# A change to a kernel

A Trainium2 kernel in Tile. Each change is traced through the code before it is run; then its result is given, and at the end why.

## The inputs

From the reference program:

~~~python
D_MODEL = 1024
BATCH = 1
SEQ = 1024
DEPTH = 1
DEC_BATCH = 8
DEC_SEQ = 1
PAST_LEN = 8192
PAGE_SIZE = 128
D_MIX = D_MODEL
N_MIXERS = 4
GROUP_W = D_MIX // N_MIXERS
HEADS_PER_MIXER = 4
HEAD_DIM = GROUP_W // HEADS_PER_MIXER
IN_WIDTH = 8 * GROUP_W
CONV_A_WIDTH = 31
CONV_D_WIDTH = 3
POOL_WINDOWS = (2, 4, 8, 16)
POOL_BUF = max(POOL_WINDOWS) - 1
CHUNK = 128
D_FF = -(-8 * D_MODEL // (3 * 256)) * 256
N_MOD = 6
RMS_EPS = 1e-6
LN_EPS = 1e-5
kernel_name = 'hymba_conv_pool_gmlp_shortconv_decoder'
_first_inputs = setup_inputs
_narrow_inputs = setup_inputs
~~~

The reference program's inputs, by name, type and shape:

~~~text
x_prompt: float32 [1, 1024, 1024]
x_sample: float32 [8, 1, 1024]
c_prompt: float32 [1, 1024]
c_sample: float32 [8, 1024]
state_conv_a: float32 [1, 8, 30, 256]
state_pool_b: float32 [1, 8, 15, 256]
state_conv_d: float32 [1, 8, 2, 256]
w_ada: float32 [1, 1024, 6144]
b_ada: float32 [1, 6144]
g_pre_mix: float32 [1, 1024]
g_post_mix: float32 [1, 1024]
w_in: float32 [1, 1024, 2048]
conv_a_w: float32 [1, 31, 256]
conv_a_b: float32 [1, 256]
ln_a_g: float32 [1, 256]
ln_a_b: float32 [1, 256]
pool_w: float32 [1, 4, 64, 64]
pool_scale: float32 [1, 256]
ln_c_g: float32 [1, 256]
ln_c_b: float32 [1, 256]
sgu_w: float32 [1, 4, 128, 128]
sgu_b: float32 [1, 4, 128]
conv_d_w: float32 [1, 3, 256]
w_out: float32 [1, 1024, 1024]
g_pre_ffn: float32 [1, 1024]
g_post_ffn: float32 [1, 1024]
w_gate: float32 [1, 1024, 2816]
w_up: float32 [1, 1024, 2816]
w_down: float32 [1, 2816, 1024]
~~~

## The kernel

This version passes the check below. Parts that the changes do not touch are left out, as marked.

~~~python
import numpy as np
import concourse.bacc as bacc
import concourse.bass as bass
import concourse.tile as tile
from concourse import mybir
from concourse.bass_utils import run_bass_kernel_spmd
F32 = mybir.dt.float32
F32R = mybir.dt.float32r
I32 = mybir.dt.int32
AF = mybir.ActivationFunctionType
ALU = mybir.AluOpType
P = 128
D = 1024
KD = 8
SEQ = 1024
ND = 8
T = SEQ + ND
GW = 256
DFF = 2816
W = 344
NC = 3
NT = DFF // P
KH = NT // 2
CW = (256, 256, 260, 260)
CO = (0, 256, 512, 772)
CP = (256, 256, 260, 252)
CM = 260
G0 = 512
ORDER_GU = ("P1", "P6", "P5", "P7", "P2", "P3", "P4")
ORDER_DN = ("P1", "P6", "P7", "P4", "P5", "P3", "P2")
NP = 3
NX = 10
RMS_EPS = 1e-6
LN_EPS = 1e-5
VB, VGPRE, VGPOST, VGFFN, VGPF = 0, 48, 56, 64, 72
VCAW, VCAB, VLAG, VLAB, VPS, VCDW, VINVW, VEPS, VW00, VB0 = 80, 142, 144, 146, 148, 150, 156, 158, 159, 161
NV = 163
IN_ORDER = [2, 0, 3, 1]
def build(nc, tc, a, o, dr):
    from contextlib import ExitStack
    ctx = ExitStack()
    with ctx:
        const = ctx.enter_context(tc.tile_pool(name="const", bufs=1))
        big = ctx.enter_context(tc.tile_pool(name="big", bufs=1))
        sm = ctx.enter_context(tc.tile_pool(name="sm", bufs=2))
        pp = ctx.enter_context(tc.tile_pool(name="pp", bufs=1, space=bass.MemoryType.PSUM))
        def psum():
            return pp.tile([P, 512], F32, tag="ps", name="ps", bufs=6)
        def psum_two():
            return pp.tile([P, 1024], F32, tag="pc", name="pc", bufs=1)
        def psum_eight():
            two = psum_two()
            return [psum() for _ in range(3)] + [two[:, :512]] + [psum() for _ in range(3)] + [two[:, 512:]]
        tagof, keep, rings = {}, [], {}
        def bt(shape, dt, tag, name):
            t = big.tile(shape, dt, tag=tag, name=name)
            tagof[id(t)] = tag
            keep.append(t)
            return t
        def ring(nm, n=3):
            i = rings.get(nm, 0)
            rings[nm] = (i + 1) % n
            return f"{nm}{i}"
        free = []
        wrs = ["wr0", "wr1", "wr2"]
        def slot(shape, name, dt=F32):
            return bt(shape, dt, free.pop(0), name)
        def drop(*tiles):
            for t in tiles:
                free.append(tagof.pop(id(t)))
        def load(shape, src, name, tag=None):
            t = const.tile(shape, F32, name=name, tag=tag or name)
            nc.sync.dma_start(out=t, in_=src)
            return t
        sides = []
        def step():
            for g in list(sides):
                if next(g, "end") == "end":
                    sides.remove(g)
        def drain(g):
            if g in sides:
                sides.remove(g)
            for _ in g:
                pass
        def put(dst, src, n=2):
            def g():
                for _ in range(n):
                    yield
                nc.sync.dma_start(out=dst, in_=src)
            sides.append(g())
        cs = sm.tile([P, KD, 32], F32, tag="tmp", name="cs", bufs=4)
        nc.sync.dma_start(out=cs, in_=a["c"])
        xk = [big.tile([P, T], F32, tag=f"y{k}", name=f"x{k}") for k in range(KD)]
        def x_load(k, part):
            if part == 0:
                nc.sync.dma_start(out=xk[k][:, 0:2 * W], in_=a["xa"][k])
            else:
                nc.sync.dma_start(out=xk[k][:, 2 * W:T], in_=a["xb"][k])
        vec = load([P, NV], a["vec"], "vec")
        ident = load([P, P], a["ident"], "ident")
        ones = const.tile([P, P], F32, name="ones")
        nc.vector.memset(ones, 1.0)
        def v(i, n=1):
            return vec[:, i:i + n]
        def fetch(src, kt, n):
            raw = bt([P, kt, n], F32, wrs.pop(0), "wr")
            nc.sync.dma_start(out=raw, in_=src)
            return raw
        def split(raw, kt, n, hi=None, lo=None, lo_eng=None):
            if hi is None:
                hi = bt([P, kt, n], F32R, ring("wh"), "wh")
                lo = bt([P, kt, n], F32R, ring("wl"), "wl")
            nc.scalar.copy(out=hi, in_=raw)
            (lo_eng or nc.gpsimd).tensor_tensor(out=lo, in0=raw, in1=hi.bitcast(F32), op=ALU.subtract)
            wrs.append(tagof.pop(id(raw)))
            return hi, lo
# ... lines 117 to 119 left out
        def add_weights(src, kt=KD, n=P, tags=None, lo_eng=None):
            stream.append((src, kt, n, tags, lo_eng))
        def w_fetch():
            if stream:
                e = stream.pop(0)
                inflight.append((fetch(*e[:3]), e))
        def w_split():
            if not inflight:
                w_fetch()
            raw, (src, kt, n, tags, lo_eng) = inflight.pop(0)
            hi = lo = None
            if tags is not None:
                hi = bt([P, kt, n], F32R, tags[0], "whx")
                lo = bt([P, kt, n], F32R, tags[1], "wlx")
            ready.append(split(raw, kt, n, hi, lo, lo_eng))
        def w_next():
            if inflight or stream:
                w_split()
            w_fetch()
        def w_take():
            if not ready:
                w_next()
            return ready.pop(0)
        def mm3(out, w, x, start, stop, more=False):
            (wh, wl), (xh, xl) = w, x
            nc.tensor.matmul(out, wh, xh, start=start, stop=False, skip_group_check=more)
            nc.tensor.matmul(out, wh, xl, start=False, stop=False, skip_group_check=more)
            nc.tensor.matmul(out, wl, xh, start=False, stop=stop, skip_group_check=more)
        def cols(c):
            return slice(W * c, W * c + W)
        def npc(c):
            return W if c < 2 else W - ND
        DS = slice(W - ND, W)
        sig = sm.tile([P, KD, 32], F32, tag="tmp", name="csig", bufs=4)
        nc.scalar.activation(out=sig, in_=cs, func=AF.Sigmoid)
        csil = const.tile([P, KD, 32], F32, tag="q3", name="csil")
        nc.vector.tensor_tensor(out=csil, in0=cs, in1=sig, op=ALU.mult)
        mod = const.tile([P, 8, 4, 9], F32, name="mod")
        sh1t = const.tile([P, KD, NX], F32, name="sh1t")
        sel = const.tile([P, 32], F32, name="sel")
        nc.vector.tensor_reduce(out=sel, in_=ident.rearrange("p (j i) -> p i j", i=32), axis=mybir.AxisListType.X, op=ALU.add)
        gmul = {}
        for nm in ("g1", "gt1", "g2", "gt2"):
            gmul[nm] = const.tile([P, KD, 9], F32, name=nm)
        first_pieces = {}
        def ada_first_fetch(k, what):
            j = 2 * k + what
            t = first_pieces[k, what] = big.tile([P, KD, P], F32, tag=("t0", "t1", "t2", "t3", "y8", "y9")[j % 6], name="adas")
            nc.sync.dma_start(out=t, in_=a["wada1"][j])
        def ada_first(k, what):
            piece = first_pieces.pop((k, what))
            acc = psum()
            for kk in range(2):
                for g in range(4):
                    nc.tensor.matmul(acc[32 * g:32 * g + 32, :P], csil[:, 2 * g + kk, :], piece[:, 2 * g + kk, :], start=(kk == 0), stop=(kk == 1))
            st = sm.tile([P, P], F32, tag="ada", name="ada", bufs=1)
            nc.scalar.copy(out=st, in_=acc[:, :P])
            yield
            tp = acc[:, 256:288]
            nc.tensor.matmul(tp, st, sel, start=True, stop=True)
            b = v(VB + 4 * (k // 2) + k % 2 + (0 if what else 2))
            if what:
                nc.vector.tensor_scalar(out=sh1t[:, k], in0=tp[:, :NX], scalar1=b, scalar2=None, op0=ALU.add)
            else:
                t = sm.tile([P, 9], F32, tag="nt", name="nt")
                nc.vector.tensor_scalar(out=t, in0=tp[:, :9], scalar1=b, scalar2=1.0, op0=ALU.add, op1=ALU.add)
                nc.vector.tensor_scalar(out=gmul["g1"][:, k], in0=t, scalar1=v(VGPRE + k), scalar2=None, op0=ALU.mult)
        def ada_fetch(s, q):
            t = bt([P, 2, 4, P], F32, wrs.pop(0), "wr")
            nc.sync.dma_start(out=t, in_=a["wada"][s, q])
            return t
        def ada_mm(acc, q, piece):
            for kk in range(2):
                k = 2 * q + kk
                for g in range(4):
                    nc.tensor.matmul(acc[32 * g:32 * g + 32, :P], csil[:, k, :], piece[:, kk, g, :], start=(k == 0), stop=(k == KD - 1))
        def ada_evac(acc, eng):
            st = sm.tile([P, P], F32, tag="ada", name="ada", bufs=1)
            (eng.copy if eng is nc.scalar else eng.tensor_copy)(out=st, in_=acc[:, :P])
            return st
        def ada_turn(st):
            tp = psum()
            nc.tensor.transpose(tp[:, :P], st, ident)
            return tp
        def ada_finish(s, st, tp=None):
            tp = tp or ada_turn(st)
            tv = tp[:, :P].rearrange("p (g r) -> p g r", g=4)[:, :, 0:9]
            nc.vector.tensor_tensor(out=mod[:, s], in0=tv, in1=v(VB + 16 + 4 * s, 4)[:, :, None].to_broadcast([P, 4, 9]), op=ALU.add)
            t = s
            nc.gpsimd.tensor_scalar(out=gmul["gt1"][:, t], in0=mod[:, s, 0], scalar1=v(VGPOST + t), scalar2=None, op0=ALU.mult)
            nc.gpsimd.tensor_scalar(out=gmul["g2"][:, t], in0=mod[:, s, 2], scalar1=1.0, scalar2=v(VGFFN + t),
                                    op0=ALU.add, op1=ALU.mult)
            nc.gpsimd.tensor_scalar(out=gmul["gt2"][:, t], in0=mod[:, s, 3], scalar1=v(VGPF + t), scalar2=None, op0=ALU.mult)
        def ada_rest():
            cur = ada_fetch(0, 0)
            st = None
            for s in range(8):
                for q in range(4):
# ... lines 218 to 222 left out
                    if (s, q) != (7, 3):
                        cur = ada_fetch(s + (q + 1) // 4, (q + 1) % 4)
                    if q == 0 and st is not None:
                        ada_finish(s - 1, st)
                st = ada_evac(acc, nc.scalar)
            yield
            ada_finish(7, st)
        def sh1(k):
            return sh1t[:, k]
        def sh2(k):
            return mod[:, k, 1]
        def newton(vv, y, t, p, out):
            nc.vector.tensor_scalar(out=t.bitcast(I32), in0=vv.bitcast(I32), scalar1=1, scalar2=None, op0=ALU.logical_shift_right)
            nc.vector.tensor_scalar(out=y.bitcast(I32), in0=t.bitcast(I32), scalar1=-1.0, scalar2=float(0x5F3759DF),
                                    op0=ALU.mult, op1=ALU.add)
            nc.vector.tensor_tensor(out=t, in0=y, in1=y, op=ALU.mult)
            nc.vector.tensor_tensor(out=t, in0=vv, in1=t, op=ALU.mult)
            nc.vector.tensor_scalar(out=p, in0=t, scalar1=0.375, scalar2=-1.25, op0=ALU.mult, op1=ALU.add)
            nc.vector.tensor_tensor(out=t, in0=p, in1=t, op=ALU.mult)
            nc.vector.scalar_tensor_tensor(out=y, in0=t, scalar=1.875, in1=y, op0=ALU.add, op1=ALU.mult)
            newton_step(vv, y, t, out)
        def newton_step(vv, y, t, out):
            nc.vector.tensor_tensor(out=t, in0=y, in1=y, op=ALU.mult)
            nc.vector.scalar_tensor_tensor(out=t, in0=vv, scalar=-0.5, in1=t, op0=ALU.mult, op1=ALU.mult)
            nc.vector.scalar_tensor_tensor(out=out, in0=t, scalar=1.5, in1=y, op0=ALU.add, op1=ALU.mult)
        def small_rsqrt(src, n, out, scale, eps):
            m = src.shape[0]
            vv = sm.tile([P, 9], F32, tag="nv", name="nv")[:m, :n]
            y = sm.tile([P, 9], F32, tag="ny", name="ny")[:m, :n]
            t = sm.tile([P, 9], F32, tag="nt", name="nt")[:m, :n]
            p = sm.tile([P, 9], F32, tag="np", name="np")[:m, :n]
            nc.vector.tensor_scalar(out=vv, in0=src, scalar1=scale, scalar2=eps, op0=ALU.mult, op1=ALU.add)
            newton(vv, y, t, p, out)
        def compact_r(S, n, out):
            nb = -(-n // P)
            offs = [min(P * b, n - P) for b in range(nb)]
            m9 = sm.tile([P, 9], F32, tag="ns", name="ns")
            for b0 in range(0, nb, 4):
                ps = psum()
                bs = range(b0, min(b0 + 4, nb))
                for b in bs:
                    nc.tensor.matmul(ps[:, P * (b - b0):P * (b - b0) + P], S[:, offs[b]:offs[b] + P], ones, start=True, stop=True)
                nc.vector.tensor_copy(out=m9[:, b0:b0 + len(bs)], in_=ps[:, :P * len(bs)].rearrange("p (b j) -> p b j", j=P)[:, :, 0])
            yield
            r9 = sm.tile([P, 9], F32, tag="nr", name="nr")
            small_rsqrt(m9[:, :nb], nb, r9[:, :nb], 1.0 / D, RMS_EPS)
            yield
            for b0 in range(0, nb, 4):
                ps = psum()
                w0 = 0
                for b in range(b0, min(b0 + 4, nb)):
                    dg = sm.tile([P, P], F32, tag="nrm", name="dg", bufs=4)
                    nc.vector.tensor_scalar(out=dg, in0=ident, scalar1=r9[:, b:b + 1], scalar2=None, op0=ALU.mult)
                    skip = P * b - offs[b]
                    nc.tensor.matmul(ps[:, w0:w0 + P - skip], ones, dg[:, skip:], start=True, stop=True)
                    w0 += P - skip
                out(ps, P * b0, w0)
# ... lines 280 to 282 left out
        def w0_fetch(k):
            w0[k] = fetch(a["w_first"][k], 1, 4 * P)
        def w0_split(k):
            raw = w0[k]
            t = w0[k] = big.tile([P, 2, 4 * P], F32R, tag=W0TAGS[k], name="w0")
            nc.scalar.copy(out=t[:, 0], in_=raw[:, 0])
            nc.gpsimd.tensor_tensor(out=t[:, 1], in0=raw[:, 0], in1=t[:, 0].bitcast(F32), op=ALU.subtract)
            wrs.append(tagof.pop(id(raw)))
        def first_w(j):
            return lambda k: (w0[k][:, 0, P * j:P * j + P], w0[k][:, 1, P * j:P * j + P])
        for j, n in enumerate(IN_ORDER):
            w_in[n] = first_w(j)
        def tile_w(w):
            return lambda k: (w[0][:, k], w[1][:, k])
        hh = [big.tile([P, T], F32R, tag=f"h{k}", name=f"hh{k}") for k in range(KD)]
        hl = [big.tile([P, T], F32R, tag=f"h{8 + k}", name=f"hl{k}") for k in range(KD)]
        yt = {}
        G1 = gmul["g1"]
        Sx = big.tile([P, 2 * W], F32, tag="y13", name="Sx")
        Sx2 = sm.tile([P, W], F32, tag="tmp", name="Sx2", bufs=4)
        rx = sm.tile([P, 2 * W], F32, tag="nw", name="rx", bufs=1)
        rx2 = const.tile([P, W], F32, tag="p3", name="rx2")
        hd = const.tile([P, KD, ND], F32, name="hd")
        LO, EXTRA, HI2 = slice(0, 2 * W), slice(2 * W, 2 * W + NX), slice(2 * W, T)
        NP2 = W - ND
        def x_square(k, S, cl, sq, eng):
            if k == 0:
                nc.scalar.activation(out=S, in_=xk[k][:, cl], func=AF.Square)
            else:
                nc.scalar.activation(out=sq, in_=xk[k][:, cl], func=AF.Square)
                eng.tensor_tensor(out=S, in0=S, in1=sq, op=ALU.add)
        def x_stat(k):
            x_square(k, Sx, LO, big.tile([P, 2 * W], F32, tag=f"y{10 + k % 2}", name="sqx"), nc.vector)
        def x_stat2(k):
            x_square(k, Sx2, slice(2 * W, T), sm.tile([P, W], F32, tag="tmp", name="sqx", bufs=4), nc.gpsimd)
        def rx_out(dst):
            return lambda ps, t0, n: nc.scalar.copy(out=dst[:, t0:t0 + n], in_=ps[:, :n])
        def gained(k, src, dst):
            nc.scalar.mul(out=hh[k][:, dst], in_=xk[k][:, src], mul=G1[:, k, 0:1])
            nc.vector.scalar_tensor_tensor(out=hl[k][:, dst], in0=xk[k][:, src], scalar=G1[:, k, 0:1], in1=hh[k][:, dst].bitcast(F32),
                                           op0=ALU.mult, op1=ALU.subtract)
        def parts(src, k, dst, eng):
            eng.tensor_copy(out=hh[k][:, dst], in_=src)
            eng.tensor_tensor(out=hl[k][:, dst], in0=src, in1=hh[k][:, dst].bitcast(F32), op=ALU.subtract)
        def gained2(k):
            gained(k, slice(2 * W, SEQ), slice(2 * W, SEQ))
            parts(hd[:, k], k, slice(SEQ, T), nc.gpsimd)
        def scaled(k, cl, r, eng):
            x = xk[k][:, cl]
            if eng is nc.vector:
                eng.scalar_tensor_tensor(out=x, in0=x, scalar=G1[:, k, 0:1], in1=r, op0=ALU.mult, op1=ALU.mult)
            else:
                eng.tensor_tensor(out=x, in0=x, in1=r, op=ALU.mult)
                nc.scalar.activation(out=x, in_=x, func=AF.Identity, scale=G1[:, k, 0:1], bias=sh1(k)[:, 0:1])
        def shifted(k, cl, eng):
            x, hi, lo = xk[k][:, cl], hh[k][:, cl], hl[k][:, cl]
            if eng is nc.vector:
                nc.scalar.activation(out=hi, in_=x, func=AF.Identity, bias=sh1(k)[:, 0:1])
                nc.vector.scalar_tensor_tensor(out=lo, in0=x, scalar=sh1(k)[:, 0:1], in1=hi.bitcast(F32), op0=ALU.add, op1=ALU.subtract)
            else:
                nc.scalar.copy(out=hi, in_=x)
                nc.vector.tensor_tensor(out=lo, in0=x, in1=hi.bitcast(F32), op=ALU.subtract)
        def eng_of(k):
            return nc.vector if k % 2 else nc.gpsimd
        for j in range(2):
            add_weights(a["w_v"][j], 4, GW, tags=(f"y{8 + 2 * j}", f"y{9 + 2 * j}"))
        for n in (6, 7, 4, 5, 12, 14, 13, 15, 10, 11):
            add_weights(a["w_in"][n])
        for n in range(KD):
            add_weights(a["w_out"][n], tags=(f"h{2 * n - 2}", f"h{2 * n - 1}") if n > 1 else None, lo_eng=nc.gpsimd if n % 2 else nc.vector)
        accs = [(n, 0) for n in (2, 3, 0)] + [(n, 1) for n in (2, 3, 0, 1)]
        first = {}
        def hx(k, c):
            return hh[k][:, cols(c)], hl[k][:, cols(c)]
        def gx(k, c):
            sl = (slice(0, W), slice(W, 2 * W + NX), HI2)[c]
            return hh[k][:, sl], hl[k][:, sl]
        def gw(c):
            return W + NX if c == 1 else W
        def start_loads(k):
            x_load(k, 0)
            w0_fetch(k)
            ada_first_fetch(k, 0)
            ada_first_fetch(k, 1)
            if k >= 4:
                x_load(2 * k - 8, 1)
                x_load(2 * k - 7, 1)
        nc.sync.dma_start(out=hd, in_=a["xd"])
        for k in range(3):
            start_loads(k)
        w0_split(0)
        g = ada_first(0, 0)
        next(g)
        next(g, None)
        gained(0, slice(0, W), slice(0, W))
        gained(0, slice(W, 2 * W), slice(W, 2 * W))
        start_loads(3)
        x_stat(0)
        g = ada_first(0, 1)
        two = psum_two()
        for key, bank in zip(accs, [psum() for _ in range(5)] + [two[:, :512], two[:, 512:]]):
            first[key] = bank
        for k in range(KD):
            for j, (n, c) in enumerate(accs):
                if k == 0 and j == 1:
                    next(g)
                if k == 0 and j == 3:
                    next(g, None)
                    parts(sh1t[:, 0], 0, EXTRA, nc.gpsimd)
                mm3(first[n, c][:, :gw(c)], w_in[n](k), gx(k, c), k == 0, k == KD - 1)
                if k < KD - 1:
                    if j == 0:
                        w0_split(k + 1)
                        if k + 4 < KD:
                            start_loads(k + 4)
                        if k in (5, 6):
                            w_fetch()
                    if j == (3 if k == 0 else 0):
                        g = ada_first(k + 1, 0)
                        next(g)
                    if j == (4 if k == 0 else 2):
                        next(g, None)
                        gained(k + 1, LO, LO)
                    if j == 4:
                        x_stat(k + 1)
                        g = ada_first(k + 1, 1)
                        next(g)
                    if j == 6:
                        next(g, None)
                        parts(sh1t[:, k + 1], k + 1, EXTRA, nc.gpsimd)
                if k == 6 and j > 3:
                    x_stat2(j - 4)
                if k == 7:
                    if j == 0:
                        for q in range(3, KD):
                            x_stat2(q)
                        comp = compact_r(Sx, 2 * W, rx_out(rx))
                        next(comp)
                        next(comp)
                        nc.gpsimd.tensor_tensor(out=hd, in0=hd, in1=G1[:, :, 1:9], op=ALU.mult)
                    if j == 3:
                        for q in range(4):
                            gained2(q)
                    if j == 5:
                        next(comp, None)
                        for q in range(4, KD - 1):
                            gained2(q)
        gained2(KD - 1)
        sgut = load([P, 4, P], a["sgut"], "sgut", "p0")
        sgub = load([P, 2, P], a["sgub"], "sgub", "q0")
        lnc = load([P, 2, GW], a["lnc"], "lnc", "p2")
        lncg, lncb = lnc[:, 0], lnc[:, 1]
        poolw = load([P, 2, P], a["poolw"], "poolw", "q1")
        icnt = load([P, 2, 16], a["icnt"], "icnt")
        sta = load([P, 2, ND, 31], a["sta"], "sta", "p1")
        stb = load([P, 2, ND, 16], a["stb"], "stb", "q2")
        std = load([P, 2, ND, 3], a["std"], "std")
        nc.gpsimd.affine_select(out=sgut, in_=sgut, pattern=[[0, 4], [1, P]], compare_op=ALU.is_ge, fill=0.0, base=0,
                                channel_multiplier=-1)
        def ytiles(k, th, tl):
            yt[k] = (bt([P, 2, G0], F32R, th, f"ya{k}"), bt([P, 2, T - G0], F32R, tl, f"yb{k}"))
        def y_parts(k, t0, t1):
            for g, (b0, b1) in enumerate(((0, G0), (G0, T))):
                s0, s1 = max(t0, b0), min(t1, b1)
                if s0 < s1:
                    yield yt[k][g][:, 0, s0 - b0:s1 - b0], yt[k][g][:, 1, s0 - b0:s1 - b0], slice(s0 - t0, s1 - t0)
        def y_split(k, src, tk, lo_eng=None):
            for hi, lo, s in y_parts(k, tk.start, tk.stop):
                nc.scalar.copy(out=hi, in_=src[:, s])
                (lo_eng or nc.vector).tensor_tensor(out=lo, in0=src[:, s], in1=hi.bitcast(F32), op=ALU.subtract)
        za, ca = {}, {}
        state = {}
        sg = {}
        def a_start(i):
            za[i] = big.tile([P, 30 + SEQ], F32, tag=f"y{12 + i}", name=f"za{i}")
            nc.gpsimd.memset(za[i][:, 0:30], 0.0)
            sg[i] = big.tile([P, T], F32, tag=f"t{i}", name="sg")
        bn = {}
        def take_bias(n):
            bn[n] = sm.tile([P, NX], F32, tag=f"bn{n}", name="bn", bufs=1)
            nc.vector.tensor_copy(out=bn[n], in_=first[n, 1][:, W:W + NX])
        def with_r(ps, c):
            t = sm.tile([P, W], F32, tag="tmp", name="tmp", bufs=4)
            nc.vector.tensor_tensor(out=t, in0=ps[:, :W], in1=rx[:, cols(c)] if c < 2 else rx2, op=ALU.mult)
            return t
        def gate(i):
            def fn(ps, c):
                n0 = npc(c)
                b = bn[2 + i]
                t = with_r(ps, c)
                nc.scalar.activation(out=sg[i][:, W * c:W * c + n0], in_=t[:, :n0], func=AF.Sigmoid, bias=b[:, 0:1])
                if c == 2:
                    nc.vector.tensor_tensor(out=t[:, DS], in0=t[:, DS], in1=b[:, 1:9], op=ALU.add)
                    nc.scalar.activation(out=sg[i][:, SEQ:T], in_=t[:, DS], func=AF.Sigmoid)
            return fn
        def value(i):
            def fn(ps, c):
                n0 = npc(c)
                b = bn[i]
                t = with_r(ps, c)
                nc.vector.scalar_tensor_tensor(out=za[i][:, 30 + W * c:30 + W * c + n0], in0=t[:, :n0], scalar=b[:, 0:1],
                                               in1=sg[i][:, W * c:W * c + n0], op0=ALU.add, op1=ALU.mult)
                if c == 2:
                    nc.vector.tensor_tensor(out=t[:, DS], in0=t[:, DS], in1=b[:, 1:9], op=ALU.add)
                    nc.vector.tensor_tensor(out=sta[:, i, :, 30], in0=t[:, DS], in1=sg[i][:, SEQ:T], op=ALU.mult)
            return fn
        def conv_a(per):
            for i in range(2):
                ca[i] = big.tile([P, T], F32, tag=f"y{14 + i}", name=f"ca{i}")
# ... lines 492 to 501 left out
            for i in range(2):
                t = sm.tile([P, ND, 31], F32, tag="nrm", name="cad", bufs=4)
# ... lines 504 to 521 left out
        def pause(n):
            for _ in range(n):
                yield
        def ln_a(grp):
            ng = len(grp)
            m = P if grp[0] < 8 else ND
            mv = sm.tile([P, 4, 2], F32, tag="mv", name="mv")
            rs = sm.tile([P, 4], F32, tag="rs", name="rs")
# ... lines 530 to 537 left out
            for j, b in enumerate(grp):
                st = sm.tile([P, 6], F32, tag="bst", name="bst")
# ... lines 540 to 543 left out
            for j, b in enumerate(grp):
                nr = sm.tile([P, GW], F32, tag="nrm", name="nrm", bufs=4)
# ... lines 546 to 549 left out
        def ln_a_back(grp, nrm):
            m = P if grp[0] < 8 else ND
            t0 = P * grp[0]
            nn = m * len(grp)
            tk = slice(t0, t0 + nn)
            for i in range(2):
                ps = psum()
                for j, b in enumerate(grp):
                    nc.tensor.transpose(ps[:, P * j:P * j + m], nrm[j][:m, P * i:P * i + P], ident[:m, :m])
                nc.scalar.activation(out=ca[i][:, tk], in_=ps[:, :nn], func=AF.Silu, scale=v(VLAG + i), bias=v(VLAB + i))
                y_split(i, ca[i][:, tk], tk, nc.gpsimd if grp[0] == 8 or i else nc.vector)
        vn, cu = {}, {}
        vds = {}
        def c_start():
            for j in range(2):
                vn[j] = big.tile([P, 4, GW], F32, tag=f"t{2 + j}", name=f"vn{j}")
        def v_units(wv):
            for grp in ((0, 1, 2, 3), (4,), (5, 6, 7), (8,)):
                ng = len(grp)
                m = P if grp[0] < 8 else ND
                mv = sm.tile([P, 4, 2], F32, tag="mv", name="mv")
                rs = sm.tile([P, 4], F32, tag="rs", name="rs")
                pss = []
                for j, b in enumerate(grp):
# ... lines 574 to 581 left out
                    st = sm.tile([P, 6], F32, tag="bst", name="bst")
# ... lines 583 to 586 left out
                for j, b in enumerate(grp):
                    if b == 8:
                        vds[0] = sm.tile([P, GW], F32, tag="nrm", name="vd", bufs=4)[:ND]
# ... lines 590 to 593 left out
        def uu(i):
            def fn(ps, c):
                if c == 0:
                    cu[i] = big.tile([P, T], F32, tag=f"t{i}", name=f"cu{i}")
                nc.scalar.copy(out=cu[i][:, cols(c)], in_=ps[:, :W])
            return fn
        def sgu(i):
            ytiles(4 + i, f"y{8 + 2 * i}", f"y{9 + 2 * i}")
            for hb in range(2):
# ... lines 603 to 608 left out
                t = const.tile([P, 4, P], F32, tag="p3", name="sgt")
# ... lines 610 to 612 left out
                if hb == 1:
                    ps = psum()
                    nc.tensor.transpose(ps[:, :ND], vds[0][:, P * i:P * i + P], ident[:ND, :ND])
                    td = sm.tile([P, ND], F32, tag="td", name="td", bufs=2)
# ... lines 617 to 621 left out
        def bb(i):
            def fn(ps, c):
                if c == 0:
                    zb[i] = big.tile([P, 16 + SEQ], F32, tag="y3" if i else "y0", name="z")
                    nc.vector.memset(zb[i][:, 0:16], 0.0)
                n0 = npc(c)
                nc.scalar.copy(out=zb[i][:, 16 + W * c:16 + W * c + n0], in_=ps[:, :n0])
                if c == 2:
                    nc.scalar.copy(out=stb[:, i, :, 15], in_=ps[:, DS])
            return fn
        def pool(i):
            z = zb[i]
            put(o["nbp"][:, i], z[:, SEQ + 1:SEQ + 16], 1)
            sa = big.tile([P, 16 + SEQ], F32, tag="y1", name="sa")
            sb = big.tile([P, 16 + SEQ], F32, tag="t0" if i else "y2", name="sb")
# ... lines 637 to 650 left out
            sd = sm.tile([P, ND], F32, tag="td", name="td", bufs=2)
# ... lines 652 to 654 left out
            t16 = sm.tile([P, 16], F32, tag="t16", name="t16")
# ... lines 656 to 671 left out
        def dc(i):
            def fn(ps, c):
                if c == 0:
                    zd[i] = big.tile([P, 2 + SEQ], F32, tag="t3" if i else "t1", name="zd")
                    nc.vector.memset(zd[i][:, 0:2], 0.0)
                n0 = npc(c)
                nc.scalar.copy(out=zd[i][:, 2 + W * c:2 + W * c + n0], in_=ps[:, :n0])
                if c == 2:
                    nc.scalar.copy(out=std[:, i, :, 2], in_=ps[:, DS])
            return fn
        def dh(i):
            def fn(ps, c):
                n0 = npc(c)
                sl = zd[i][:, 2 + W * c:2 + W * c + n0]
                nc.vector.tensor_tensor(out=sl, in0=ps[:, :n0], in1=sl, op=ALU.mult)
                if c == 2:
                    nc.vector.tensor_tensor(out=std[:, i, :, 2], in0=ps[:, DS], in1=std[:, i, :, 2], op=ALU.mult)
            return fn
        def conv_d(i):
            cd[i] = big.tile([P, T], F32, tag="t0" if i else "t2", name="cd")
            put(o["ndp"][:, i], zd[i][:, SEQ:SEQ + 2], 2)
            for dst, src in ((cd[i][:, :SEQ], [zd[i][:, j:j + SEQ] for j in range(3)]), (cd[i][:, SEQ:T], [std[:, i, :, j] for j in range(3)])):
                nc.vector.tensor_scalar(out=dst, in0=src[0], scalar1=v(VCDW + 3 * i), scalar2=None, op0=ALU.mult)
                for j in (1, 2):
                    nc.vector.scalar_tensor_tensor(out=dst, in0=src[j], scalar=v(VCDW + 3 * i + j), in1=dst, op0=ALU.mult, op1=ALU.add)
                yield
            if i == 1:
                put(o["nds"], std[:, :, :, 1:3], 2)
        def db(i):
            def fn(ps, c):
                if c == 0:
                    ytiles(6 + i, f"y{2 * i}", f"y{2 * i + 1}")
                sl = cd[i][:, cols(c)]
                nc.vector.tensor_tensor(out=sl, in0=ps[:, :W], in1=sl, op=ALU.mult)
                y_split(6 + i, sl, cols(c))
            return fn
        def proj(n, c, fn):
            if (n, c) in first:
                ps = first.pop((n, c))
            else:
                ps = psum()
                for k in range(KD):
                    mm3(ps[:, :W], w_in[n](k), hx(k, c), k == 0, k == KD - 1)
                step()
            fn(ps, c)
        order = [(6, uu(0)), (7, uu(1)), (4, bb(0)), (5, bb(1)), (12, dc(0)), (14, dh(0)), (13, dc(1)), (15, dh(1)), (10, db(0)), (11, db(1))]
        ada_gen = ada_rest()
        conv_gen = conv_a((2, 3))
        pools = [pool(0), pool(1)]
        a_start(0)
        a_start(1)
        fns = {2: gate(0), 0: value(0), 3: gate(1), 1: value(1)}
        def gained_proj(n, c):
            ps = first[n, c] = psum()
            for k in range(KD):
                mm3(ps[:, :W], w_in[n](k), gx(k, c), k == 0, k == KD - 1)
        def evac(n, c):
            fns[n](first.pop((n, c)), c)
        gained_proj(1, 0)
        for n in (2, 3, 0, 1):
            take_bias(n)
        comp = compact_r(Sx2, W, rx_out(rx2))
        evac(2, 0)
        evac(3, 0)
        next(comp)
        next(comp)
        evac(0, 0)
        gained_proj(2, 2)
        next(comp, None)
        evac(2, 1)
        evac(3, 1)
        for k in range(KD):
            scaled(k, LO, rx, eng_of(k))
        evac(0, 1)
        evac(1, 1)
        evac(1, 0)
        w_split()
        gained_proj(0, 2)
        for k in range(4):
            shifted(k, LO, eng_of(k))
        evac(2, 2)
        evac(0, 2)
        w_split()
        w_fetch()
        gained_proj(3, 2)
        for k in range(4, KD):
            shifted(k, LO, eng_of(k))
        evac(3, 2)
        gained_proj(1, 2)
        CL2 = slice(2 * W, SEQ)
        for k in range(KD):
            scaled(k, CL2, rx2[:, :NP2], eng_of(k))
        nc.gpsimd.tensor_tensor(out=hd, in0=hd, in1=rx2[:, None, DS].to_broadcast([P, KD, ND]), op=ALU.mult)
        nc.gpsimd.tensor_tensor(out=hd, in0=hd, in1=sh1t[:, :, 1:9], op=ALU.add)
        evac(1, 2)
        c_start()
        wv = [w_take(), w_take()]
        vu = v_units(wv)
        sides.append(ada_gen)
        for i, _ in enumerate(vu):
            if i < 4:
                for k in (2 * i, 2 * i + 1):
                    shifted(k, CL2, eng_of(k))
                    parts(hd[:, k], k, slice(SEQ, T), nc.gpsimd)
            step()
            if i == 1:
                w_next()
            if i == 3:
                sides.append(conv_gen)
        for idx, (n, fn) in enumerate(order):
            w_in[n] = tile_w(w_take())
            if n == 10:
                for g in pools:
                    drain(g)
            if n == 11:
                drain(ada_gen)
            for c in range(NC):
                proj(n, c, fn)
                if n == 11:
                    if c == 0:
                        w_fetch()
                        w_split()
                    else:
                        w_fetch()
                elif c == 0:
                    w_split()
                    if n == 10:
                        w_split()
                elif c == 1:
                    w_fetch()
            if n in (6, 7):
                sides.append(sgu(n - 6))
            if n in (4, 5):
                sides.append(pools[n - 4])
            if n in (14, 15):
                sides.append(conv_d(n - 14))
        while "a0" not in state:
            step()
        wo = []
        def wo_tile(n):
            while len(wo) <= n:
                wo.append(w_take())
            return wo[n]
        V = nc.vector
        BL = (("P1", "P2"), ("B12", "P3"))
        def room(n):
            while len(free) < n:
                yield
        def newton_psum(sums, yp, tp, n, out):
            vv = sm.tile([P, 9], F32, tag="nv", name="nv")[:, :n]
            y = sm.tile([P, 9], F32, tag="ny", name="ny")[:, :n]
            p = sm.tile([P, 9], F32, tag="np", name="np")[:, :n]
# ... lines 824 to 836 left out
        def compact(S, w, wait=3):
            offs = [min(P * b, w - P) for b in range(-(-w // P))]
            nb = len(offs)
            ps = psum()
# ... lines 841 to 843 left out
            r9 = sm.tile([P, 9], F32, tag="nr", name="nr")[:, :nb]
            newton_psum(sums, ps[:, 384:384 + nb], ps[:, 392:392 + nb], nb, r9)
            dg = sm.tile([P, 3, P], F32, tag="tmp", name="dg", bufs=4)
# ... lines 847 to 854 left out
        def sq_tile(Q, src, n):
            nc.scalar.activation(out=Q[:, n if n < 2 else 2 + n % 2], in_=src, func=AF.Square)
        def sq_add(Q, n, eng):
            if n % 2 and n > 1:
                eng.tensor_tensor(out=Q[:, 0:2], in0=Q[:, 0:2], in1=Q[:, 2:4], op=ALU.add)
            if n == KD - 1:
                eng.tensor_tensor(out=Q[:, 0], in0=Q[:, 0], in1=Q[:, 1], op=ALU.add)
        def squares(Q, halves, eng, each=1):
            for n2 in range(4):
                nc.scalar.activation(out=Q[:, 0:2] if n2 == 0 else Q[:, 2:4], in_=halves[n2 // 2][:, 2 * (n2 % 2):2 * (n2 % 2) + 2], func=AF.Square)
                sq_add(Q, 2 * n2 + 1, eng)
                yield from pause(each)
        def times_r(out, x, r, w):
            V.tensor_tensor(out=out, in0=x, in1=r[:, None, :w].to_broadcast([P, 4, w]), op=ALU.mult)
        hB, TB = {}, {}
        def split_t(g, p, src, eng):
            yield from room(2)
            w = src.shape[-1]
            hi, lo = slot([P, 4, w], f"th{p}", F32R), slot([P, 4, w], f"tl{p}", F32R)
            nc.scalar.copy(out=hi, in_=src)
            yield
            yield
            eng.tensor_tensor(out=lo, in0=src, in1=hi.bitcast(F32), op=ALU.subtract)
            TB[g, p] = (hi, lo)
        def norm(c, m, Q):
# ... lines 880 to 887 left out
            for i in range(2):
                times_r(m[i], m[i], r, w)
                (V if last and i else nc.gpsimd).tensor_tensor(out=m[i], in0=m[i], in1=x[i], op=ALU.add)
                yield
            drop(*x)
# ... lines 893 to 934 left out
        MS = [m for k in range(KH) for m in (k, k + KH)]
        SB, PB, raws = {}, {}, {}
        def s_fetch(m):
            yield from room(2)
            raws[m] = [slot([P, 2, 4 * P], "wraw") for _ in range(2)]
            for t, nm in zip(raws[m], ("w_gate", "w_up")):
                nc.sync.dma_start(out=t.rearrange("p b (k n) -> p (b k) n", n=P), in_=a[nm][m])
        def split_s(name, src, eng, lag=0):
            yield from room(1)
            t = slot([P, 2, 4 * P], name, F32R)
            nc.scalar.copy(out=t[:, 0], in_=src)
            yield from pause(lag)
            eng.tensor_tensor(out=t[:, 1], in0=src, in1=t[:, 0].bitcast(F32), op=ALU.subtract)
            return t
        def plain_build(i):
            m = MS[i]
            if m not in raws:
                yield from s_fetch(m)
            for r in range(2):
                for b in range(2):
                    PB[m, r, b] = yield from split_s("plain", raws[m][r][:, b], nc.gpsimd if b else V, 1)
                    yield
                drop(raws[m][r])
            yield from s_fetch(MS[i + 1])
        def s_build(i):
            m = MS[i]
            if m not in raws:
                yield from s_fetch(m)
            ra, rb = raws[m]
            a11, a12, a21, a22 = ra[:, 0], ra[:, 1], rb[:, 0], rb[:, 1]
            s1, s2, s3, s4 = (const.tile([P, 4 * P], F32, tag=f"p{q}", name="ssum") for q in range(4))
            def first(p, src, eng):
                SB[m, p] = yield from split_s(f"s{p}", src, eng)
                yield from pause(2)
# ... lines 969 to 983 left out
        KO = (4, 5, 2, 3, 6, 7, 0, 1)
        free.extend(["t0", "t1", "t2", "t3", "h0", "h1", "h14", "h15"])
        w_next()
        for c in range(4):
            w, n0 = CW[c], CP[c]
            if c == 1:
                drain(conv_gen)
                used = [tagof[id(t)] for e in wo[:2] for t in e]
                free.extend([x for x in ("wr0", "wr1", "wr2", "wh0", "wh1", "wh2", "wl0", "wl1", "wl2") if x not in used] + ["y14", "y15"])
            m = [slot([P, 4, w], f"m{c}") for _ in range(2)]
            Q = slot([P, 4, w], "sq")
            held = {}
            def out_mm(n, part):
                if n not in held:
                    held[n] = psum()
                o0 = (c % 2) * w
                for i, k in list(enumerate(KO))[part]:
                    x = yt[k][c // 2]
                    mm3(held[n][:, :w], tile_w(wo_tile(n))(k), (x[:, 0, o0:o0 + w], x[:, 1, o0:o0 + w]), i == 0, i == KD - 1)
            for n in range(KD):
                if c == 0 and n == 0:
                    out_mm(0, slice(0, 6))
                    step()
                    out_mm(1, slice(0, 6))
                    out_mm(0, slice(6, KD))
                elif c == 0 and n == 1:
                    out_mm(1, slice(6, KD))
                else:
# ... lines 1012 to 1019 left out
                G = gmul["gt1"]
# ... lines 1021 to 1031 left out
                def builders():
                    yield from pause(6)
                    for i in range(NP):
                        yield from plain_build(i)
                sides.append(builders())
        ev, at = {}, {}
        def act_tile(m):
            if m not in at:
                at[m] = slot([P, 2, 2, CM], "act")
                nc.gpsimd.memset(at[m][:, :, 0, CW[0]:], 0.0)
            return at[m]
        def wait_for(*keys):
            for d, k in keys:
                while k not in d:
                    step()
        def plain_unit(m, c):
            g, j, w = c // 2, c % 2, CW[c]
            if m not in at:
                while not free:
                    step()
            t = act_tile(m)
            bank = [psum(), psum()]
            for r in range(2):
                for b in range(2):
                    wait_for((PB, (m, r, b)), (TB, (g, BL[j][b])))
                    s, (th, tl) = PB[m, r, b], TB[g, BL[j][b]]
                    for k in range(4):
                        mm3(bank[r][:, :w], (s[:, 0, P * k:P * k + P], s[:, 1, P * k:P * k + P]), (th[:, k], tl[:, k]), b == 0 and k == 0, b == 1 and k == 3)
                    step()
                if r == 0:
                    sg = sm.tile([P, CM], F32, tag="nrm", name="sg", bufs=4)[:, :w]
                    nc.scalar.activation(out=sg, in_=bank[0][:, :w], func=AF.Silu)
            V.tensor_tensor(out=t[:, j, g, :w], in0=bank[1][:, :w], in1=sg, op=ALU.mult)
        def gu_mm(bank, m, p, g, start):
            s, (th, tl) = SB[m, p], TB[g, p]
            for k in range(4):
                mm3(bank[:, :CW[2 * g]], (s[:, 0, P * k:P * k + P], s[:, 1, P * k:P * k + P]), (th[:, k], tl[:, k]), start and k == 0, k == 3, not start)
        def gu_unit(m, p, g):
            w = CW[2 * g]
            if p == "P1":
                ev[m, g] = e = {}
                e["s1"] = sm.tile([P, CM], F32, tag="nrm", name="s1", bufs=4)[:, :w]
                e["u2"] = sm.tile([P, W], F32, tag="tmp", name="u2", bufs=4)[:, :w]
                e["u3"] = const.tile([P, CM], F32, tag=f"q{g}", name="u3")[:, :w]
                e["sg"] = const.tile([P, CM], F32, tag=f"q{2 + g}", name="sg")[:, :w]
# ... lines 1077 to 1136 left out
        def sums():
            for g, key in ((0, (1, "P2")), (1, (1, "P3"))):
                while key not in TB:
                    yield
                yield from t_sums(g)
        steps = [(p, k) for p in ORDER_DN for k in range(KH)]
        raw, S2, T2 = {}, {}, {}
        SSRC = {"P6": 1, "P7": 2, "P5": 0, "P3": 3}
        TSRC = {"P1": ("a", None), "P6": ("t", 1), "P7": ("t", 2), "P4": ("t", 3), "P5": ("t", 0), "P3": ("b", 1), "P2": ("b", 0)}
        def d_load(i):
            p, k = steps[i]
            while k not in stored or p in SSRC and k not in summed:
                yield
            yield from room(2)
            raw[i] = x = slot([P, 2, 520], "draw")
            src = dr["s", k][:, SSRC[p]] if p in SSRC else a["w_down"][k + (KH if p != "P1" else 0), :, (512 if p == "P4" else 0):(1024 if p == "P4" else 512)]
            nc.sync.dma_start(out=x[:, 0, :512], in_=src)
            nm, j = TSRC[p]
            src = dr[nm, k] if j is None else dr[nm, k][:, j]
            nc.sync.dma_start(out=x[:, 1].rearrange("p (g n) -> p g n", g=2), in_=src)
        def d_make(i):
            k = steps[i][1]
            yield from room(2)
            x = raw.pop(i)
            s, t = slot([P, 2, 512], "ds", F32R), slot([P, 2, 520], "dt", F32R)
            nc.scalar.copy(out=t[:, 0], in_=x[:, 1])
            nc.scalar.copy(out=s[:, 0], in_=x[:, 0, :512])
            part[i] = k, x, s, t
        def d_low(i):
            k, x, s, t = part.pop(i)
            V.tensor_tensor(out=t[:, 1], in0=x[:, 1], in1=t[:, 0].bitcast(F32), op=ALU.subtract)
            (V if k % 2 else nc.gpsimd).tensor_tensor(out=s[:, 1], in0=x[:, 0, :512], in1=s[:, 0].bitcast(F32), op=ALU.subtract)
            drop(x)
            S2[i], T2[i] = s, t
        def d_mm(bank, i, mp, g, start, stop, more=False):
            s, t, w = S2[i], T2[i], CW[2 * g]
            mm3(bank[:, :w], (s[:, 0, P * mp:P * mp + P], s[:, 1, P * mp:P * mp + P]), (t[:, 0, CM * g:CM * g + w], t[:, 1, CM * g:CM * g + w]), start, stop, more)
        part = {}
        def feeder():
            load = make = 0
            while make < len(steps):
                if load < min(make + 4, len(steps)) and (len(free) > 4 or load == make):
                    yield from d_load(load)
                    load += 1
# ... lines 1181 to 1197 left out
        for q, (m, c) in enumerate(seq):
            if q == len(seq) - NP - 2:
                sides.append(s_build(NP))
            plain_unit(m, c)
            if c == 1 and m == pm[-1]:
                drop(*TB.pop((0, "B12")))
            if c == 3:
# ... lines 1205 to 1208 left out
        for i in range(NP, NT):
            m = MS[i]
            last = i + 1 == NT
            while not free:
                step()
            act_tile(m)
            if last:
                sides.append(fd)
            for j, p in enumerate(ORDER_GU):
                for g in range(2):
                    wait_for((SB, (m, p)), (TB, (g, p)))
                    gu_unit(m, p, g)
                    if j == 0 and g == 0 and not last:
                        sides.append(s_build(i + 1))
                    if last:
# ... lines 1224 to 1228 left out
        C = {}
        GT = gmul["gt2"]
        Qs = {}
        def half(c, t, i):
            n0 = CP[c]
            if c not in Qs:
                yield from room(1)
                Q = Qs[c] = slot([P, 4, CW[c]], "sq")
# ... lines 1237 to 1240 left out
            else:
                Q = Qs[c]
# ... lines 1243 to 1253 left out
        def final(c, lo, hi, eng):
# ... lines 1255 to 1261 left out
            Q = Qs.pop(c)
# ... lines 1263 to 1273 left out
        BANK = {"P1": "X", "P6": "Y", "P7": "Y", "P4": "Y", "P5": "W", "P3": "W"}
        for p in ORDER_DN[:-1]:
# ... lines 1276 to 1279 left out
            for k in range(KH):
                i = now[0]
                while i not in S2:
                    step()
                for u in range(8):
                    g, q = u // 4, u % 4
                    w = CW[2 * g]
                    d_mm(banks[u], i, q, g, first and k == 0, k == KH - 1, not first)
                    if k == KH - 1:
                        if q == 0 and p in ("P1", "P6", "P7", "P4"):
                            while not free:
                                step()
                            C[nm, g] = slot([P, 4, w], nm)
# ... lines 1293 to 1314 left out
        for k in range(KH):
            while base + k not in S2:
                step()
            w = CW[2]
# ... lines 1319 to 1332 left out
        Q = Qs[0]
# ... lines 1334 to 1351 left out
        try:
            while True:
                next(gen)
        except StopIteration as e:
            r = e.value
# ... lines 1357 to 1372 left out
    tiles = []
# ... lines 1374 to 1411 left out
    def st(nm, n):
        s = np.zeros((P, 2, ND, n), np.float32)
        s[..., :n - 1] = f(nm)[0].reshape(ND, n - 1, 2, P).transpose(3, 2, 0, 1)
        return s
# ... lines 1416 to 1423 left out
OUTS = {"y0": (2, 2, P, 4, CW[0]), "y1": (2, 2, P, 4, CW[2]), "nap": (P, 2, 30), "nbp": (P, 2, 15), "ndp": (P, 2, 2), "nas": (P, 2, ND, 30),
        "nbs": (P, 2, ND, 15), "nds": (P, 2, ND, 2), "nv": (ND, GW)}
def kernel(**inputs):
    arrays = _layout(inputs)
    nc = bacc.Bacc("TRN2", target_bir_lowering=False, num_devices=1, dynamic_dma_scratch_size=1024)
    a = {k: nc.dram_tensor(f"in_{k}", w.shape, F32, kind="ExternalInput").ap() for k, w in arrays.items()}
    o = {k: nc.dram_tensor(f"out_{k}", s, F32, kind="ExternalOutput").ap() for k, s in OUTS.items()}
    dr = {}
    for c in range(4):
        for i in range(2):
            dr["x", c, i] = nc.dram_tensor(f"x1_{c}_{i}", (P, 4, CW[c]), F32, kind="Internal").ap()
    for k in range(KH):
        dr["a", k] = nc.dram_tensor(f"a_{k}", (P, 2, CM), F32, kind="Internal").ap()
        dr["s", k] = nc.dram_tensor(f"s_{k}", (P, 4, 4 * P), F32, kind="Internal").ap()
        dr["b", k] = nc.dram_tensor(f"b_{k}", (P, 2, 2, CM), F32, kind="Internal").ap()
        dr["t", k] = nc.dram_tensor(f"t_{k}", (P, 4, 2, CM), F32, kind="Internal").ap()
# ... lines 1440 to 1449 left out
~~~

## The check

Each version is built for the chip and then run in the instruction-level simulator with its race detector on. The run must end, and the outputs must be finite and agree with the reference within bounds. A version can fail by a data race, a semaphore race, a deadlock, NaN or inf, wrong values, a read of memory that it has not written, or a refusal by the build. The simulator fills memory that was never written with NaN and refuses most reads of bytes that still belong to an earlier tile. Tile gives a tile its slot at its first write; tiles of one tag take their slots in the order in which the code first writes them, while other ready work may be reordered; a deadlock over slots is found when the kernel is built.

## Change 1, to the kernel above

~~~diff
--- before.py
+++ after.py
@@ -424,7 +424,6 @@
                         for q in range(4):
                             gained2(q)
                     if j == 5:
-                        next(comp, None)
                         for q in range(4, KD - 1):
                             gained2(q)
         gained2(KD - 1)
@@ -721,13 +720,15 @@
         a_start(0)
         a_start(1)
         fns = {2: gate(0), 0: value(0), 3: gate(1), 1: value(1)}
-        def gained_proj(n, c):
+        def gained_proj(n, c, g=None):
             ps = first[n, c] = psum()
             for k in range(KD):
+                if k == 3 and g is not None:
+                    next(g, None)
                 mm3(ps[:, :W], w_in[n](k), gx(k, c), k == 0, k == KD - 1)
         def evac(n, c):
             fns[n](first.pop((n, c)), c)
-        gained_proj(1, 0)
+        gained_proj(1, 0, comp)
         for n in (2, 3, 0, 1):
             take_bias(n)
         comp = compact_r(Sx2, W, rx_out(rx2))
@@ -736,8 +737,7 @@
         next(comp)
         next(comp)
         evac(0, 0)
-        gained_proj(2, 2)
-        next(comp, None)
+        gained_proj(2, 2, comp)
         evac(2, 1)
         evac(3, 1)
         for k in range(KD):
@@ -749,13 +749,13 @@
         gained_proj(0, 2)
         for k in range(4):
             shifted(k, LO, eng_of(k))
+        w_split()
+        w_fetch()
+        for k in range(4, KD):
+            shifted(k, LO, eng_of(k))
+        gained_proj(3, 2)
         evac(2, 2)
         evac(0, 2)
-        w_split()
-        w_fetch()
-        gained_proj(3, 2)
-        for k in range(4, KD):
-            shifted(k, LO, eng_of(k))
         evac(3, 2)
         gained_proj(1, 2)
         CL2 = slice(2 * W, SEQ)
~~~

### Trace

1. The diff, hunk by hunk.
 - Hunk 1 removes the third `next(comp, None)` at k == 7, j == 5. That call runs the last stage of `compact_r(Sx, 2 * W, rx_out(rx))`, which takes PSUM tag "ps" and writes `rx`.
 - Hunk 2 gives `gained_proj` a generator, advanced at k == 3. `gained_proj(1, 0, comp)` now runs that last stage.
 - Hunk 3 moves the last stage of the second `comp` (`Sx2` to `rx2`) inside `gained_proj(2, 2, comp)`.
 - Hunk 4 puts `w_split`, `w_fetch`, `shifted(4..7, LO)` and `gained_proj(3, 2)` before `evac(2, 2)` and `evac(0, 2)`.

2. PSUM census at the end of the main loop. `psum()` uses tag "ps" with `bufs=6`, one bank each. `psum_two()` holds the other two banks. `accs` has 3 + 4 = 7 keys: (2,0), (3,0), (0,0), (2,1), (3,1), (0,1), (1,1). The first five take `[psum() for _ in range(5)]`; (0,1) and (1,1) take the halves of `two`. So five of six "ps" slots are held and one rotates. During k = 0..6 `ada_first` uses the rotating slot. At k == 7, j == 0 the first `next(comp)` has nb = 6, so b0 = 0 and 4, giving two "ps" tiles in turn. Each is released by the `tensor_copy` into `m9`. That still closes.

3. Does the first `comp` keep its generator position? Two `next(comp)` calls at j == 0 reach the second `yield`, after `small_rsqrt`. The name `comp` is rebound to the `Sx2` generator only after `gained_proj(1, 0, comp)`. The last stage is therefore executed, and `rx` has a writer before `evac(2, 0)`. No unwritten read arises here.

4. Which "ps" tiles are live when that stage now runs? In `gained_proj(1, 0, comp)`, `ps = first[n, c] = psum()` is first written by `mm3` at k = 0, with k = 1 and 2 following. That takes the sixth slot. At k == 3, `next(g, None)` runs `ps = psum()` for b0 = 0, whose first write is `nc.tensor.matmul(ps[:, w0:w0 + P - skip], ones, dg[:, skip:], ...)`. This is a seventh "ps" tile while (2,0), (3,0), (0,0), (2,1), (3,1) and (1,0) hold six. Slots of one tag are given in first-write order, so it cannot overtake (1,0).

5. Can any of the six be released without that tile? Each one's last reader is an `evac`:
 - (2,0), (3,0), (0,0) and (1,0) are read by `with_r`: `in0=ps[:, :W], in1=rx[:, cols(c)]`.
 - (2,1) and (3,1) are read by `take_bias` without `rx`, but also by `with_r` in `evac(2, 1)` and `evac(3, 1)`, again with `rx`.
 `rx` is written only by `rx_out(rx)`: `nc.scalar.copy(out=dst[:, t0:t0 + n], in_=ps[:, :n])`, from the seventh tile (columns 0:512) and an eighth (512:688). `cols(0)` is 0:344 and `cols(1)` 344:688, so every reader needs the seventh tile's copy. The tile waits for a slot, the slot for an `evac`, and the `evac` for `rx`. The cycle is closed.

6. Could `two` or a spare bank break it? "pc" is another tag, and 6 + 2 banks already fill the 8 banks that the Trainium skill's PSUM page gives. Also (1,0) needs `evac(1, 0)`, which comes later and reads `rx`. In the earlier order the last stage ran with five slots held, before (1,0) was first written. Nothing in the new order supplies a sixth free slot.

7. Hunk 3, were execution to arrive there. After `evac(2, 0)`, `evac(3, 0)` and `evac(0, 0)`, the held "ps" tiles are (2,1), (3,1), (1,0) and (2,2). `Sx2` has n = 344, nb = 3, so one more tile: five of six. `rx2` is first read by `evac(2, 2)`, later. This closes.

8. Hunk 4. (2,2), (0,2) and (3,2) are held together: three of six. `shifted(k, LO, ...)` writes columns 0:688 of `hh` and `hl`, while `gx(k, 2)` reads `HI2`, 688:1032, so they are disjoint. `evac(2, 2)` still writes `sg` before `evac(0, 2)` reads it. The weight queue keeps its order: split, split, fetch. This closes too.

9. Interleaving the broadcast matmuls inside the (1,0) accumulation would place them in another bank, so `first_mm` would not clear the group's bits, by the Trainium skill's PSUM page. No value fault comes from there.

10. Weighing: the one fault is step 5's slot cycle on tag "ps". It depends on no timing, since first writes in the tag follow code order and all six holders wait on `rx`. The left-out lines do not lie between these accesses. The forecast is a deadlock over slots, found while the kernel is being built.

Verdict before the run: it deadlocks (chance of passing: 3 in 100).

### Result

The version deadlocked.

~~~text
DeadlockException: Deadlock detected!
Tile wr_1096 (needed by I-1097, InstDMACopy from kernel.py::189) is waiting for a slot of tag 'wr2' of pool 'big' (bufs=1); all of that tag's slots are held by wr_529.
Tile ps_782 (needed by I-785, InstMatmult from kernel.py::277) is waiting for a slot of tag 'ps' (without tag= or offset=, a tile's tag is its name) of pool 'pp' (bufs=6); all of that tag's slots are held by ps_172, ps_173, ps_174, ps_175, ps_176, ps_772.
Tile dg_797 (needed by I-798, InstTensorScalarPtr from kernel.py::275) is waiting for a slot of tag 'nrm' of pool 'sm' (bufs=4); all of that tag's slots are held by dg_783, dg_786, dg_789, dg_792.
If the tiles on a line above must be live at the same time, raise bufs= for their tag or give some of them another tag.
  line 1440, in kernel: with tile.TileContext(nc) as tc:
~~~

## Trying a fix

Step 5 of the trace found this cycle: ps_782 is its seventh tile, ps_172 to ps_176 are the five banks of `accs`, and ps_772 is (1,0). The fifth diagonal, dg_797, waits behind ps_782's matmuls; wr_1096, whose holder wr_529 is split later in the code, is likely a consequence.

~~~diff
--- before.py
+++ after.py
@@ -729,5 +729,6 @@
         def evac(n, c):
             fns[n](first.pop((n, c)), c)
-        gained_proj(1, 0, comp)
+        next(comp, None)
+        gained_proj(1, 0)
         for n in (2, 3, 0, 1):
             take_bias(n)
~~~

The last stage now first writes its two tiles while five "ps" slots are held; each uses the sixth in turn, is released by its copy into `rx`, and only then does (1,0) take that slot. The stage still runs after the main loop, and hunks 3 and 4 stay. The second `comp` reaches five of six slots. The remaining risk is a fault of the reordered splits and evacuations that the deadlock hid; their operands and queue order look sound. Chance of passing: 93 in 100.

The patched version passed the check.

The run confirms that the slot cycle is gone and no second fault showed; the patched version was not run on a chip. The patch cures the fault and gives up running the first `comp`'s last stage inside (1,0)'s accumulation. Its old place, k == 7, j == 5, also has five slots held. "the five banks of `accs`" is wrong: `accs` has seven keys, two in `two`. Hunks 3 and 4 were run only together, so neither was tested alone.

## Why change 1 failed

The rule that decides the case is the one printed with the check: tiles of one tag get their slots at their first writes, in code order, here with `bufs=6`. A tile cannot be served when every holder's release depends on that tile's own result.

Before the change, `next(comp, None)` at k == 7, j == 5 ran the stage with five slots held, so its two tiles took turns in the sixth before (1,0) was first written.

On a chip. The build stops while the instructions are being ordered, so no program exists and nothing reaches a chip.

The trace in hindsight. Steps 4 and 5 decided it, resting on the census of step 2, and they hold. Recounted: 688 columns give six blocks, written as 512 and 176 columns; `Sx2` with 344 columns gives three blocks and one tile, so five of six slots, as step 7 says. The failing build did not complete the order that steps 7 and 8 concern; the patched version keeps `gained_proj(2, 2, comp)` and the regrouped `evac(2, 2)`, and it passes. Step 9 was tested only for (2,2), since the patched version no longer interleaves the stage with (1,0).

To carry over. When a stage that takes a tile moves past the first write of another long-lived tile of the same tag, in PSUM or SBUF, count the holders at the new place and check whether any can be released without that stage's output.
